# A change to a kernel

A Trainium2 kernel in raw Bass. Each change is traced through the code before it is run; then its result is given, and at the end why.

## The inputs

From the reference program:

~~~python
D_MODEL = 1024
BATCH = 1
SEQ = 512
DEPTH = 1
M_HEADS = 4
M_HEAD_DIM = 128
M_WIDTH = M_HEADS * M_HEAD_DIM
CONV_W = 4
CHUNK = 128
A_HEADS = 8
A_HEAD_DIM = 64
A_WIDTH = A_HEADS * A_HEAD_DIM
DIL_PATTERNS = ((128, 1), (512, 4), (2048, 16))
N_BUCKETS = 32
MAX_DISTANCE = 2048
MIX_WIDTH = M_WIDTH + A_WIDTH
IN_SIZES = (M_WIDTH, M_WIDTH, M_WIDTH, M_HEADS, M_HEADS, A_WIDTH, A_WIDTH, A_WIDTH)
IN_COLS = 3 * M_WIDTH + 2 * M_HEADS + 3 * A_WIDTH
PEER_HEADS = 8
N_KEYS = 128
N_EXPERTS = N_KEYS * N_KEYS
PEER_QDIM = 256
PEER_TOPK = 16
PEER_BLOCK = 128
EPS = 1e-6
DEPTH_2 = 2
CTX_LEN = 256
GRID_W = 64
N_MIXERS = 3
HEAD_DIM = 64
N_HEADS = D_MODEL // HEAD_DIM
N_KV_HEADS = max(1, N_HEADS // 4)
NA_WIN_H = 8
NA_WIN_W = 16
NA_QCOLS = 16
NA_KCOLS = NA_QCOLS + NA_WIN_W
SWA_RADIUS = 128
Q_BLOCK = 128
ROPE_THETA = 10000.0
D_FF = ((8 * D_MODEL // 3 + 127) // 128) * 128
CONV_W_2 = 3
RMS_EPS = 1e-6
NEG_INF = -1e30
N_LAYERS_NA = (DEPTH_2 + N_MIXERS - 1) // N_MIXERS
def setup_inputs(seed=0):
    out = dict(first_inputs(seed))
    for name, value in second_inputs(seed + 1).items():
        if name != "x":
            out[name + "_2"] = value
    return out
def setup_inputs(seed=0):
    import zlib
    import numpy as np
    out = dict(_drawn_inputs(seed))
    spreads = {}
    factors = {'norm1_g': 3.17,
     'conv_b': 4.444,
     'ig_b': 64.0,
     'mh_norm_g': 7.935,
     'skip_m': 8.0,
     'qn_g': 8.0,
     'kn_g': 8.0,
     'norm2_g': 8.0,
     'w_query': 4.022,
     'sub_keys1': 4.097,
     'sub_keys2': 4.085,
     'expert_u': 4.453,
     'expert_v': 4.028,
     'g_attn_2': 8.0,
     'g_ffn_2': 7.183,
     'na_g_q_2': 8.0,
     'na_g_k_2': 8.0,
     'na_rpb_2': 6.71,
     'swa_g_q_2': 8.0,
     'swa_g_k_2': 21.662,
     'swa_sink_2': 8.0,
     'ffn_conv_b_2': 7.74}
    for name, (base, spread) in spreads.items():
        noise = np.random.default_rng([zlib.crc32(name.encode()), seed]).standard_normal(out[name].shape)
        drawn = base * np.exp(spread * noise) if base else spread * noise
        out[name] = jnp.asarray(drawn.astype(out[name].dtype))
    for name, factor in factors.items():
        out[name] = (out[name] * factor).astype(out[name].dtype)
    return out
~~~

## The kernel

This version passes the check below. Parts that the changes do not touch are left out, as marked.

~~~python
import numpy as np
import concourse.bass as bass
from concourse import mybir
F32 = mybir.dt.float32
U32 = mybir.dt.uint32
FR = mybir.dt.float32r
ALU = mybir.AluOpType
ACT = mybir.ActivationFunctionType
AX_X = mybir.AxisListType.X
P = 128
BANK = 512
D = 1024
KD = D // P
SEQ = 512
CTX = 256
TOK = SEQ + CTX
TILES = SEQ // P
ALL_TILES = TOK // P
EPS = 1e-6
NEG = -1e30
RING = 4
M_HEADS = 4
CHUNKS = SEQ // P
UNITS = CHUNKS * M_HEADS
DIL_HEADS = 8
HEAD = 64
# ... lines 27 to 32 left out
KV_HEADS = 4
# ... lines 34 to 38 left out
FF_CHUNKS = D_FF // P
# ... lines 40 to 50 left out
    out, at = {}, 0
# ... lines 52 to 61 left out
BIG = H_HIGH + KD * TOK
H_LOW = 47064
FREE = BIG + 3 * KD * TOK
class Chain:
    def __init__(self, sem):
        self.sem, self.n = sem, 0
# ... lines 68 to 76 left out
        self.sem, self.base = sem, 0
    def at(self, n):
        return n + self.base
class Core:
    def __init__(self, nc):
# ... lines 82 to 87 left out
        self.weights_in = [Signal(nc.alloc_semaphore(f"weights_in{r}")) for r in range(RING)]
# ... lines 89 to 98 left out
        self.w_high, self.w_low, self.x_high, self.x_low = (self.shared(s) for s in ("w_high", "w_low", "x_high", "x_low"))
    def place(self, name, at, *shape, dtype=F32, rows=P):
        n = int(np.prod(shape))
        assert at + n <= SBUF_FLOATS, (name, at + n, SBUF_FLOATS)
        return self.nc.alloc_sbuf_tensor_at(name, [rows, *shape], dtype, offset=SBUF_START + 4 * at)
    def sem(self, name):
        return self.nc.alloc_semaphore(name)
    def shared(self, name):
        if name not in self.signals:
            self.signals[name] = Signal(self.nc.alloc_semaphore(name))
        return self.signals[name]
# ... lines 110 to 112 left out
        at, n = CONSTS[name]
# ... lines 114 to 129 left out
    def __init__(self, k, pieces, at=PICKS_AT, buffers=None, direct=1):
        k.names += 1
        self.k, self.nc, self.pieces, self.width, self.direct = k, k.nc, pieces, sum(n for _, n in pieces), direct
# ... lines 133 to 161 left out
    nc.tensor.matmul(bank, w_high, x_high, start=first, stop=False)
    nc.tensor.matmul(bank, w_high, x_low, start=False, stop=False)
    return nc.tensor.matmul(bank, w_low, x_high, start=False, stop=last)
class Ahead:
# ... lines 166 to 176 left out
        self.raw = [k.place(f"ahead_raw{k.names}_{r}", at, self.kp, P) for r, at in enumerate(raw_at)]
        self.high, self.low = ([k.place(f"ahead_{s}{k.names}_{r}", split_at[2 * i + r], self.kp, P, dtype=FR) for r in range(2)]
                               for i, s in enumerate(("high", "low")))
        self.loaded = [k.shared(f"ahead_in{r}") for r in range(self.n)]
        self.rounded, self.ready = k.shared("ahead_high"), k.shared("ahead_low")
        self.at = [s.base for s in self.loaded], self.rounded.base, self.ready.base
        for s, n in [(s, 16) for s in self.loaded] + [(s, self.n - self.first) for s in (self.rounded, self.ready)]:
            s.base += n
    def load(self, sp, split=0, last_runs=0):
        for r in list(range(self.first, self.n)) + list(range(self.first)):
            if self.left and self.left[r] is not None:
                sp.wait_ge(self.k.w_low.sem, split - self.left[r])
# ... lines 189 to 191 left out
            sp.dma_start(self.raw[r][:, :, :], source).then_inc(self.loaded[r].sem, 16)
    def round(self, act, r):
        act.wait_ge(self.loaded[r].sem, self.at[0][r] + 16)
        self.nc.scalar.activation(self.high[r][:, :, :], self.raw[r][:, :, :], ACT.Copy).then_inc(self.rounded.sem, 1)
    def subtract(self, pool, r):
# ... lines 197 to 201 left out
    def wait_exact(self, pe):
        pe.wait_ge(self.loaded[0].sem, self.at[0][0] + 16)
def product(k, block, w, n_chunks, k_chunks, pieces, high, low, at, epilogue, scalar=None, full=None, norm=None, parts=1,
# ... lines 205 to 209 left out
    raw = [k.place(f"w_raw{k.names}_{r}", at + r * kp * P, kp, P) for r in range(n_raw)]
# ... lines 211 to 214 left out
    w_high, w_low = (ahead.high, ahead.low) if ahead else (
# ... lines 216 to 219 left out
    width = sum(n for _, n in pieces)
# ... lines 221 to 226 left out
    def _(sp):
        if norm and norm.loads:
            norm.loads.x(sp)
        def load(it, r):
            sp.wait_ge(k.w_low.sem, k.w_low.at(it * RING + (r + 1)))
# ... lines 232 to 234 left out
            sp.dma_start(raw[r % n_raw][:, :, :], source).then_inc(k.weights_in[r % n_raw].sem, 16)
        if ahead:
            sp.wait_ge(k.w_low.sem, k.w_low.at(0))
        for r in range(done):
            sp.sem_inc(k.weights_in[r % n_raw].sem, 16)
        for r in range(done, RING):
            load(0, r)
            if r == 0:
                sp.wait_ge(k.weights_in[0].sem, k.weights_in[0].at(16))
# ... lines 244 to 258 left out
    def _(act):
# ... lines 260 to 263 left out
        def round_weights(it, r):
            act.wait_ge(k.weights_in[r % n_raw].sem, k.weights_in[r % n_raw].at(it * (16 * parts) + 16 * (r // n_raw + 1)))
            if not (isinstance(it, int) and it * RING + r < 2):
                act.wait_ge(k.product_done.sem, k.product_done.at((it * RING + (r - 1)) * n_pieces))
            nc.scalar.activation(w_high[r % 2][:, :, :], raw[r % n_raw][:, :, :], ACT.Copy).then_inc(k.w_high.sem, 1)
        if ahead:
            act.wait_ge(k.w_low.sem, k.w_low.at(0))
            act.sem_inc(k.w_high.sem, done)
        if norm:
            norm.squares(act)
            norm.factor(act)
            if not ahead:
                act.sem_inc(k.w_high.sem, 1)
# ... lines 277 to 280 left out
        elif full is not None:
            for c in range(k_chunks):
                nc.scalar.activation(high[:, c, 0:width], full[:, c, 0:width], ACT.Copy).then_inc(k.x_high.sem, 1)
# ... lines 284 to 325 left out
    def _(pool):
        def weights_low(it, r):
            pool.wait_ge(k.w_high.sem, k.w_high.at(it * RING + (r + 1)))
            nc.gpsimd.tensor_tensor(w_low[r % 2][:, :, :], raw[r % n_raw][:, :, :], w_high[r % 2][:, :, :].bitcast(F32), ALU.subtract
                                    ).then_inc(k.w_low.sem, 1)
# ... lines 331 to 338 left out
        pool.sem_inc(k.w_low.sem, n_raw + unsplit)
# ... lines 340 to 362 left out
    def _(pe):
        def chunk(it, r):
            pe.wait_ge(k.w_low.sem, k.w_low.at(it * RING + (n_raw + r + 1)))
# ... lines 366 to 376 left out
        def chunk_exact():
            if ahead:
                ahead.wait_exact(pe)
            else:
                pe.wait_ge(k.weights_in[0].sem, k.weights_in[0].at(16))
# ... lines 382 to 443 left out
class Modulation:
    def __init__(self, k, t, jobs, cond_at, at, small_at=None):
# ... lines 446 to 449 left out
        self.ring = [k.place(f"mod_w{k.names}_{r}", at + r * D, D) for r in range(MOD_RING)]
# ... lines 451 to 454 left out
    def block(self, i, it, r):
        first, step, _ = self.jobs[i]
        return it * (RING * step) + (first + r * step)
    def load(self, sp, it, r):
        n = len(self.jobs)
        for i in range(n):
            j = r * n + i
            sp.wait_ge(self.used.sem, self.used.at(it * (RING * n) + (j + 1)))
            sp.dma_start(self.ring[j % MOD_RING][:, :], self.w[self.block(i, it, r)]).then_inc(self.w_in[j % MOD_RING].sem, 16)
    def load_cond(self, act):
        act.dma_start(self.cond[:, :, :], self.c.rearrange("p (c d) -> p c d", d=D)).then_inc(self.cond_in.sem, 16)
# ... lines 466 to 472 left out
    def vector(self, dve, it, r):
        k, nc, n = self.k, self.nc, len(self.jobs)
        for i, (_, _, conds) in enumerate(self.jobs):
            j = r * n + i
            dve.wait_ge(self.w_in[j % MOD_RING].sem, self.w_in[j % MOD_RING].at(it * (16 * n) + 16 * (j // MOD_RING + 1)))
            for c in range(conds):
                ins = nc.vector.scalar_tensor_tensor(self.products[:, :], self.ring[j % MOD_RING][:, :], 1.0, self.cond[:, c, :], ALU.mult, ALU.mult,
# ... lines 480 to 500 left out
class Norm:
    def __init__(self, k, pieces, gain, shift=None, first=None, loads=None, v_context=None):
# ... lines 503 to 505 left out
        self.width = sum(n for _, n in pieces)
# ... lines 507 to 509 left out
        self.sq_ready, self.pair_ready, self.sum_ready, self.v_ready, self.y_ready, self.h_ready = (
            k.shared(f"norm_{x}") for x in ("sq_ready", "pair_ready", "sum_ready", "v_ready", "y_ready", "h_ready"))
# ... lines 512 to 525 left out
    def scalar(self, act):
# ... lines 527 to 534 left out
        for c in range(KD):
            act.wait_ge(self.exact_ready.sem, self.exact_ready.at(c + 1))
            nc.scalar.activation(k.h_high[:, c, 0:self.width], self.h[:, c, 0:self.width], ACT.Copy).then_inc(k.x_high.sem, 1)
# ... lines 538 to 549 left out
    def vector(self, dve):
# ... lines 551 to 562 left out
        for i, (t0, n) in enumerate(pieces[0:1] if self.v_context is not None else pieces):
            ins = nc.vector.tensor_scalar(self.v[:, t0:t0 + n], k.psum[:, i, 0:n], 1.0 / D, EPS, ALU.mult, ALU.add)
# ... lines 565 to 573 left out
        for c in range(KD):
            dve.wait_ge(k.x_high.sem, k.x_high.at(c + 1))
            nc.vector.tensor_tensor(k.h_low[:, c, 0:w], self.h[:, c, 0:w], k.h_high[:, c, 0:w].bitcast(F32), ALU.subtract).then_inc(k.x_low.sem, 1)
    def count(self):
        if self.loads:
            for s, n in [(self.sq_ready, KD), (self.pair_ready, KD // 2)] + [(s, 16) for s in self.loads.x_in]:
                s.base += n
        if self.shift is not None:
# ... lines 582 to 592 stand in the diff
    steps = [(b, c) for b in range(n_blocks) for c in range(KD)]
    with nc.Block() as block:
# ... lines 595 to 603 stand in the diff
                x.sync_last(sp)
        @block.gpsimd
        def _(pool):
            for x in beside:
                x.gpsimd(pool)
# ... lines 609 to 618 stand in the diff
                if s + RING - 1 < len(steps):
                    round_rows(s + RING - 1)
                if c == KD - 1:
                    for i in range(tiles):
                        act.wait_ge(k.product_done.sem, k.product_done.at(s * tiles + i + 1))
                        for place, n0, n in out(b, i):
                            ins = nc.scalar.activation(place, k.psum[:, (b * tiles + i) % n_banks, n0:n0 + n], ACT.Copy)
                        ins.then_inc(taken.sem, 1)
                for x in beside:
# ... lines 628 to 641 stand in the diff
                    job = b * tiles + i
                    if c == 0 and job >= n_banks:
                        pe.wait_ge(taken.sem, taken.at(job - n_banks + 1))
                    t = slice(i * P, (i + 1) * P)
                    split_product(nc, k.psum[:, job % n_banks, 0:width], k.h_high[:, c, t], k.h_low[:, c, t], high[s % RING][:, 0:width], low[s % RING][:, 0:width],
                                  c == 0, c == KD - 1).then_inc(k.product_done.sem, 1)
# ... lines 648 to 654 stand in the diff
    taken.base += n_blocks * tiles
    for x in beside:
        x.count()
class First:
    def __init__(self, k):
        self.pT = k.place("projT", BIG, 16, SEQ)
        self.v_aug = k.place("v_aug", 24576, UNITS, P + 1)
        self.va = k.place("va", 26640, CHUNKS, BANK)
# ... lines 663 to 667 left out
FIRST_ROWS_AT, FIRST_WIDTH = 28800, (2 * BANK + 2 * M_HEADS) // 3
DIL_TAB_AT = 41896
class Cell:
    def __init__(self, k, t, f):
        self.k, self.nc, self.t, self.f = k, k.nc, t, f
        at = PICKS_AT
# ... lines 674 to 714 left out
    def sync_last(self, sp):
        pass
    def gpsimd(self, pool):
        pass
    def scalar(self, act, s):
        nc, f = self.nc, self.f
        if s - 1 in self.QK:
# ... lines 722 to 724 left out
            if i % 2 == 0:
                nc.scalar.activation(self.q_of(h), self.k.psum[:, 5, :], ACT.Copy).then_inc(self.qk_taken, 1)
            else:
                nc.scalar.activation(self.kT[:, 2 * h:2 * h + 2, :], self.k.psum[:, 5, :].rearrange("p (a b) -> p a b", b=CTX), ACT.Copy, scale=M_SCALE).then_inc(self.qk_taken, 1)
# ... lines 729 to 743 left out
        if s == 21:
            act.wait_ge(self.rows_turned, 1)
            nc.scalar.activation(self.cols[:, 0:3, :].rearrange("p a u -> p (a u)"), self.turned[:, 0:3 * UNITS], ACT.Exp)
            nc.scalar.activation(self.cols[:, 3, :], self.turned[:, 3 * UNITS:4 * UNITS], ACT.Copy).then_inc(self.cols_ready, 1)
# ... lines 748 to 788 left out
    def vector(self, dve, s):
# ... lines 790 to 815 left out
        if s == 10:
            dve.wait_ge(self.soft_ready, 1)
            nc.vector.tensor_tensor(self.lf[:, :], self.lf[:, :], self.soft[:, :], ALU.subtract).then_inc(self.lf_ready, 1)
# ... lines 819 to 825 left out
        if s == 16:
# ... lines 827 to 834 left out
            nc.vector.tensor_tensor(self.decay_line[:, :], self.m_line[:, 0:UNITS], self.t_line[:, :], ALU.subtract).then_inc(self.line_ready, 1)
        if s == 19:
# ... lines 837 to 843 left out
            nc.vector.tensor_tensor(self.leastT[:, :], self.lowT[:, :], self.bT[:, :], ALU.subtract).then_inc(self.rows_ready, 1)
# ... lines 845 to 855 left out
def stage_mlstm(k, f, cell):
# ... lines 857 to 861 left out
    at = FIRST_ROWS_AT + 3 * RING * FIRST_WIDTH + M_HEADS * SEQ
    sT = k.place("m_sT", at, UNITS, P)
    square = k.place("m_square", at + UNITS * P, UNITS, P)
    den, mean, y, work = (k.place("m_" + x, at + 2 * UNITS * P + i * UNITS, UNITS) for i, x in enumerate(("den", "mean", "y", "work")))
    (carried, first_state, states_ready, spread, weighted, scored, products_ready, num_summed, num_taken, squared, mean_ready, y_ready, h_ready, h_turned) = (
        k.sem("m_" + s) for s in ("carried", "first_state", "states_ready", "spread", "weighted", "scored", "products_ready", "num_summed", "num_taken",
# ... lines 868 to 877 left out
    with nc.Block() as block:
        @block.tensor
        def _(pe):
            def keys(n):
# ... lines 882 to 888 left out
                mm.then_inc(spread, 1)
# ... lines 890 to 922 left out
        def _(act):
            def weigh(n):
                act.wait_ge(spread, n + 1)
# ... lines 926 to 935 left out
            def root(g):
                c = slice(groups[g][0] * M_HEADS, groups[g][1] * M_HEADS)
                act.wait_ge(mean_ready, g + 1)
                k.act(act, nc.scalar.activation(y[:, c], mean[:, c], ACT.Ln))
                nc.scalar.activation(y[:, c], y[:, c], ACT.Exp, scale=-0.5).then_inc(y_ready, 1)
            act.wait_ge(carried, 1)
            nc.scalar.activation(state[:, 0, 0:3, :], ps[:, 0, 0:3 * W1].rearrange("p (h d) -> p h d", d=W1), ACT.Copy)
            nc.scalar.activation(state[:, 0, 3, :], carry(3), ACT.Copy).then_inc(first_state, 1)
# ... lines 944 to 953 left out
        def _(dve):
# ... lines 955 to 967 left out
            def mean_of(g):
# ... lines 969 to 977 left out
                nc.vector.tensor_scalar(mean[:, c], mean[:, c], 1.0 / P, EPS, ALU.mult, ALU.add).then_inc(mean_ready, 1)
# ... lines 979 to 1020 left out
HEADS_AT_ONCE = 32
GROUP = 4
class HeadNorm:
# ... lines 1024 to 1026 left out
        self.width = max(sum(n for _, n in pieces) for _, pieces, _ in jobs)
# ... lines 1028 to 1035 left out
        self.squared_act, self.squared_dve, self.summed, self.mean_ready, self.y_ready, self.y_done, self.y_out, self.scaled = (
            k.shared("head_norm_" + s) for s in ("squared", "y_split", "summed", "v_ready", "y_ready", "y_rounded", "spread_loaded", "scaled"))
        self.spread_in = [k.shared(f"chunk_in{i}") for i in range(n_slots)]
    def squared(self, j):
        x, pieces, _ = self.jobs[j]
# ... lines 1041 to 1044 left out
    def sync(self, sp, s):
        if s == self.out_at:
            sp.wait_ge(self.y_done.sem, self.y_done.at(1))
            sp.dma_start(self.rows.ap(), self.y[:, :]).then_inc(self.y_out.sem, 16)
        if s == self.out_at + 1:
            sp.wait_ge(self.y_out.sem, self.y_out.at(16))
# ... lines 1051 to 1058 left out
    def spread(self, sp, j):
        if j >= self.n_slots:
            sp.wait_ge(self.scaled.sem, self.scaled.at(j - self.n_slots + 1))
        w = sum(n for _, n in self.jobs[j][1])
        for half in range(2):
            row = HEADS_AT_ONCE * (j % GROUP) + 2 * (j // GROUP) + half
            sp.dma_start(self.slots[j % self.n_slots][half * HEAD:(half + 1) * HEAD, 0:w], bass.AP(self.rows, row * self.width, [[0, HEAD], [1, w]])
                         ).then_inc(self.spread_in[j % self.n_slots].sem, 16)
# ... lines 1067 to 1127 left out
class DilatedTable:
    LENGTH = SEQ + P
    def __init__(self, k, t, tab, at):
# ... lines 1131 to 1135 left out
        self.tables_in, self.rel_ready, self.line_summed, self.line_ready, self.line_out, self.skew_out, self.skew_in = (k.shared("table_" + s).sem for s in (
# ... lines 1137 to 1186 left out
        self.tiles = self.n_keys // P
def stage_attention(k, name, pairs, scores_at, turned_at, stat_at, then, then_at, sink=None, table=None, then_after=0):
# ... lines 1189 to 1205 left out
    with nc.Block() as block:
# ... lines 1207 to 1310 left out
        def _(act):
# ... lines 1312 to 1316 left out
            def copy(w, half):
# ... lines 1318 to 1320 left out
                nc.scalar.activation(pT[:, buf_T(w, half), 0:pairs[w].n_keys], turned_tiles[:, 0:pairs[w].n_keys], ACT.Copy).then_inc(copied.sem, 1)
            def store(w):
                if pairs[w].stores:
                    act.wait_ge(summed.sem, summed.at(2 * w + 2))
                for to, source in pairs[w].stores:
                    nc.scalar.activation(to, source, ACT.Copy).then_inc(stored.sem, 1)
# ... lines 1327 to 1376 left out
def first_block(k, t, upto=99):
# ... lines 1378 to 1382 left out
    width = FIRST_WIDTH
    def parts(b, i):
        at = 0
        for place, n in ((f.gates[:, i, :], 2 * M_HEADS), *((f.v_aug[:, i * M_HEADS + h, 0:P], P) for h in range(M_HEADS)), (f.va[:, i, :], BANK)):
# ... lines 1387 to 1401 left out
    with k.nc.Block() as block:
        high, low = k.place("mix_high", BIG, KD, SEQ, dtype=FR), k.place("mix_low", BIG + KD * SEQ, KD, SEQ, dtype=FR)
# ... lines 1404 to 1432 left out
class Values:
    def __init__(self, k, t, f):
        self.k, self.nc, self.f = k, k.nc, f
        at = BIG
# ... lines 1437 to 1468 left out
    def round_v(self, act, r):
        self.nc.scalar.activation(self.v_high[r % 4][:, :], self.v_raw[r % 4][:, :], ACT.Copy).then_inc(self.v_high_ready, 1)
    def subtract_v(self, pool, r):
        self.nc.gpsimd.tensor_tensor(self.v_low[r % 4][:, :], self.v_raw[r % 4][:, :], self.v_high[r % 4][:, :].bitcast(F32), ALU.subtract).then_inc(self.v_split, 1)
def stage_pick(k, t, f, early, values):
# ... lines 1474 to 1476 left out
    at = BIG
# ... lines 1478 to 1496 left out
    at = max(at, BIG + 2 * N_KEYS * GATE_TOK)
# ... lines 1498 to 1528 left out
    with nc.Block() as block:
# ... lines 1530 to 1600 left out
        def _(pe):
# ... lines 1602 to 1608 left out
            def spread(it, g):
                pe.wait_ge(hot_ready, it * per_tile + (g + 1))
                pe.wait_ge(taken, it * per_tile + (g + 1))
                for j in range(group):
                    mm = nc.tensor.matmul(k.psum[:, g % 4, j * P:(j + 1) * P], hot1[g % 2][:, j, :], hot2[g % 2][:, j, :], start=True, stop=True)
                mm.then_inc(summed, 1)
# ... lines 1615 to 1652 left out
        def _(act):
            def round_u(c0, r):
# ... lines 1655 to 1657 left out
                nc.scalar.activation(u_high[r % 2][:, :, :], u_raw[r % 2][:, :, :], ACT.Copy).then_inc(u_high_ready, 1)
# ... lines 1659 to 1666 left out
            def take_gates(it, g):
# ... lines 1668 to 1672 left out
                nc.scalar.activation(o, k.psum[:, g % 4, :].rearrange("p (t c) -> p t c", c=N_KEYS), ACT.Copy).then_inc(taken, 1)
# ... lines 1674 to 1702 left out
        def _(dve):
# ... lines 1704 to 1711 left out
            with dve.Fori(0, TILES) as it:
# ... lines 1713 to 1724 left out
                nc.vector.tensor_tensor(weight, top[:, :, :], top[:, :, 0:1].to_broadcast([P, PEER_HEADS, TOPK]), ALU.subtract).then_inc(shifted, 1)
# ... lines 1726 to 1777 left out
def stage_values(k, b, then):
# ... lines 1779 to 1785 left out
    def loaded(it, r):
# ... lines 1787 to 1790 left out
    with nc.Block() as block:
# ... lines 1792 to 1808 left out
        def _(act):
            def pair_of(it, q, more=True):
                for r in range(q * pair, (q + 1) * pair):
                    act.wait_ge(gated, it * 8 + (4 + r + 1))
                    nc.scalar.activation(a_high[r % 4][:, :], a_full[r % 4][:, :], ACT.Copy).then_inc(a_high_ready, 1)
                if more:
                    for r in range((q + 1) * pair, (q + 2) * pair):
                        act.wait_ge(b.v_in[r % 4], loaded(it, r))
# ... lines 1817 to 1830 left out
        def _(pool):
            def subtract(it, r):
# ... lines 1833 to 1860 left out
        def _(dve):
            dve.sem_inc(gated, 4)
            dve.sem_inc(x_added, KD)
            def prepare(it, q):
                for r in range(q * pair, (q + 1) * pair):
                    dve.wait_ge(b.p_in[r % 4], loaded(it, r))
                    dve.wait_ge(b.g_in[q % 2], g_loaded(it, q))
                    nc.vector.tensor_tensor(by_gate(a_full[r % 4]), by_gate(p_slot[r % 4]), g_pair[q % 2][:, :, r % pair, :], ALU.mult).then_inc(gated, 1)
                for r in range(q * pair, (q + 1) * pair):
                    dve.wait_ge(a_high_ready, it * 8 + (r + 1))
                    nc.vector.tensor_tensor(a_low[r % 4][:, :], a_full[r % 4][:, :], a_high[r % 4][:, :].bitcast(F32), ALU.subtract).then_inc(a_split, 1)
# ... lines 1872 to 1914 left out
class NaTable:
    GROUPS = ((0, 2), (2, 4), (4, 8), (8, NA_HEADS))
    PAIRS = ALL_TILES
    def __init__(self, k, t, tab):
        self.k, self.nc, self.rows, self.tab = k, k.nc, t["rpb_rows"], tab
        self.loaded = [k.sem(f"na_table_in{i}") for i in range(len(self.GROUPS))]
        self.cleared, self.masked = k.sem("na_table_cleared"), k.sem("na_heads_masked")
    def load(self, sp, g):
        for h in range(*self.GROUPS[g]):
            for half in range(2):
                row = bass.AP(self.rows.tensor, h * RPB_H * GRID_W * P + GRID_W - 1, [[P - 1, GRID_W], [GRID_W * P, RPB_H], [1, GRID_W]])
                sp.dma_start(self.tab[half * HEAD:(half + 1) * HEAD, h, half:half + RPB_H, :], row).then_inc(self.loaded[g], 16)
# ... lines 1927 to 1933 left out
    def mask(self, pool, h):
        window = self.k.const("window").unsqueeze(1).to_broadcast([P, RPB_H + 1, GRID_W])
        g = [h < end for _, end in self.GROUPS].index(True)
        pool.wait_ge(self.loaded[g], 32 * (self.GROUPS[g][1] - self.GROUPS[g][0]))
        self.nc.gpsimd.tensor_tensor(self.tab[:, h, :, :], window, self.tab[:, h, :, :], ALU.subtract).then_inc(self.masked, 1)
# ... lines 1939 to 1942 left out
    def sync_last(self, sp):
        pass
    def scalar(self, act, s):
        pass
    def tensor(self, pe, s):
        pass
    def vector(self, dve, s):
        pass
# ... lines 1951 to 1954 left out
    def beside(self, pool, w):
# ... lines 1956 to 1958 left out
    def count(self):
        pass
NA_O_AT, NA_O_SPLIT = BIG + KD * TOK, FREE
def na_layer(k, t, layer, ahead):
    b = Layer(k, layer)
    both = PIECES
    with k.nc.Block() as block:
        product(k, block, t["na_qk"], 2 * KD, KD, both, k.h_high, k.h_low, FREE,
                copy_to(k, lambda it, r, i: one(b.qk, it * RING + r, *both[i]), both), norm=modulated_norm(k, layer, "g_attn", 0, both, k.v_context[:, :]),
                side=Modulation(k, t, ((MODS, 1, 2), (MODS + 2 * KD, 1, 1)), 28672, 28672 + 2 * D, 38912),
                split_at=NA_QK_SPLIT, ahead=ahead)
    tab = k.place("na_tab", FREE, NA_HEADS, RPB_H + 1, GRID_W)
    table = NaTable(k, t, tab)
    rows_at = FREE + 2 * (RPB_H + 1) * GRID_W + 5 * TOK
    heads = HeadNorm(k, "na_norm", [(x[:, c, :], both, k.par(g)) for c in range(KD) for x, g in ((b.q, "na_gq"), (b.key, "na_gk"))], rows_at - 5 * TOK, rows_at - TOK, PICKS_AT, 4,
                     period=1, sum_after=0, mean_at=4, factor_at=5, out_at=10, per_read=3, scale_at=9, per_step=3, queries=k.par("na_gq"))
    stage_rows(k, t["na_v"], 2, BANK, ALL_TILES, lambda n, i: [(b.v[:, i, n * BANK:(n + 1) * BANK], 0, BANK)], rows_at, (table, heads), 6)
    pairs = []
    for g in range(NA_HEADS // 2):
        context = [(b.key[h, g, SEQ:TOK], CTX) for h in HALVES]
        for i in range(ALL_TILES):
# ... lines 1980 to 1985 left out
            elif i == ALL_TILES - 1:
# ... lines 1987 to 1991 left out
    ahead = Ahead(k, t["na_o"], KD, FREE + RING * D, NA_O_SPLIT)
    behind = FREE + NA_HEADS * (RPB_H + 1) * GRID_W
    stage_attention(k, "na", pairs, [H_HIGH + i * TOK for i in range(4)] + [behind, behind + TOK], H_HIGH + 4 * TOK, PICKS_AT, ahead, (34, 40), table=table,
                    then_after=3 * ALL_TILES)
    up_ahead = Ahead(k, t[f"ffn_up{layer}"], KD, H_LOW, FFN_SPLITS[layer], exact=True)
    with k.nc.Block() as block:
        high, low = split_of_q(k, "na", layer)
        product(k, block, t["na_o"], KD, KD, both, high, low, NA_O_AT, add_to_x(k, lambda c, i: mod_col(k, layer, 2, c, i), both), full=b.q, sums=Squares(k, both),
                side=Modulation(k, t, ((4 * KD, 1, 2), (MODS + 4 * KD, 1, 1)), NA_O_AT + RING * D, NA_O_AT + RING * D + 2 * D, FREE - 2 * D),
# ... lines 2001 to 2004 left out
SWA_SPLIT, SWA_O_SPLIT = FREE - 40, FREE + 10 * TOK
SWA_AT = SWA_SPLIT + RING * D
SWA_K_SPLIT = SWA_AT + RING * D
ROPE_AT = BIG + (KD + KV_HEADS) * TOK
SWA_WIDTH = KV_HEADS * HEAD
SWA_V_AT = SWA_SPLIT - ALL_TILES * SWA_WIDTH
class Rotary:
    def __init__(self, k, t, layer, b, ahead):
        self.k, self.nc, self.t, self.layer, self.b, self.ahead = k, k.nc, t, layer, b, ahead
        self.n_keys, self.n = KV_HEADS, KV_HEADS + KD
        self.raw = [k.place(f"swa_raw{r}", SWA_AT + r * D, KD, P) for r in range(RING)]
# ... lines 2016 to 2018 left out
        self.slots = [k.place(f"swa_slot{r}", slots_at + r * TOK, TOK) for r in range(GROUP)]
        self.y = k.place("swa_y", slots_at + GROUP * TOK, TOK)
        self.v, self.u = (k.place(f"swa_{x}", SWA_K_SPLIT + GROUP * SEQ + i * TOK, TOK) for i, x in enumerate("vu"))
        self.squares = [k.place(f"swa_squares{r}", SWA_K_SPLIT + r * SEQ, SEQ) for r in range(GROUP)]
        self.factors = [self.nc.dram_tensor(f"swa_factors{g}", (P, TOK), F32) for g in range(3)]
# ... lines 2024 to 2030 stand in the diff
        return PIECES if n < self.n_keys else LATENT
    def width(self, n):
        return TOK if n < self.n_keys else SEQ
    def place(self, n):
        return self.b.key[:, n, :] if n < self.n_keys else self.b.q[:, n - self.n_keys, :]
# ... lines 2036 to 2045 left out
    def swap(self, sp, n):
        sp.wait_ge(self.taken.sem, self.taken.at(n + 1))
        if n >= GROUP:
            sp.wait_ge(self.rotated.sem, self.rotated.at(n - GROUP + 1))
        half = HEAD // 2
        for to in range(0, P, half):
            source = to + half if to // half % 2 == 0 else to - half
            sp.dma_start(self.swapped[n % GROUP][to:to + half, :], self.place(n)[source:source + half, 0:SEQ]).then_inc(self.swap_in[n % GROUP].sem, 16)
    def factors_out(self, sp, g):
        sp.wait_ge(self.y_done.sem, self.y_done.at(g + 1))
        sp.dma_start(self.factors[g].ap(), self.y[:, :]).then_inc(self.y_out.sem, 16)
    def spread(self, sp, g):
        sp.wait_ge(self.y_out.sem, self.y_out.at(16 * (g + 1)))
        for j in range(GROUP):
            n = GROUP * g + j
            if g:
                sp.wait_ge(self.scaled.sem, self.scaled.at(n - GROUP + 1))
            for h in range(2):
                sp.dma_start(self.slots[j][h * HEAD:(h + 1) * HEAD, 0:self.width(n)], bass.AP(self.factors[g], (HEADS_AT_ONCE * j + h) * TOK, [[0, HEAD], [1, self.width(n)]])
                             ).then_inc(self.spread_in[j].sem, 16)
    def take(self, act, n):
# ... lines 2067 to 2071 left out
        for (t0, m), bank in zip(self.pieces(n), self.banks(n)):
            ins = nc.scalar.activation(self.square_slot(n)[:, t0:t0 + m], bank, ACT.Square)
        ins.then_inc(self.squared.sem, 1)
        for (t0, m), bank in zip(self.pieces(n), self.banks(n)):
            ins = nc.scalar.activation(self.place(n)[:, t0:t0 + m], bank, ACT.Copy, scale=gain)
        ins.then_inc(self.taken.sem, 1)
# ... lines 2078 to 2083 stand in the diff
        pe.wait_ge(self.squared.sem, self.squared.at(GROUP * (g + 1)))
        pe.wait_ge(self.taken.sem, self.taken.at(self.n_keys))
        heads = self.k.const("heads")[:, HEADS_AT_ONCE - 2:2 * HEADS_AT_ONCE - 2]
        for (t0, m), bank in zip(self.pieces(GROUP * g), self.sum_banks(g)):
            for j in range(GROUP):
                mm = self.nc.tensor.matmul(bank[HEADS_AT_ONCE * j:HEADS_AT_ONCE * (j + 1), :], heads, self.square_slot(GROUP * g + j)[:, t0:t0 + m], start=True, stop=True)
        mm.then_inc(self.summed.sem, 1)
    def mean(self, dve, g):
        dve.wait_ge(self.summed.sem, self.summed.at(g + 1))
        for (t0, m), bank in zip(self.pieces(GROUP * g), self.sum_banks(g)):
            ins = self.nc.vector.tensor_scalar(self.v[:, t0:t0 + m], bank, 1.0 / HEAD, EPS, ALU.mult, ALU.add)
        ins.then_inc(self.mean_ready.sem, 1)
    def refine(self, dve, g):
        w = self.width(GROUP * g)
        dve.wait_ge(self.y_ready.sem, self.y_ready.at(g + 1))
        newton(self.k, dve, self.y[:, 0:w], self.v[:, 0:w], self.u[:, 0:w])
        dve.sem_inc(self.y_done.sem, 1)
    def rotate(self, dve, n):
        nc, V = self.nc, self.k.dve
        x, other = self.place(n)[:, 0:SEQ], self.swapped[n % GROUP][:, :]
        if n == 0:
            dve.wait_ge(self.rope_in.sem, self.rope_in.at(16))
        dve.wait_ge(self.swap_in[n % GROUP].sem, self.swap_in[n % GROUP].at(64 * (n // GROUP + 1)))
        nc.vector.tensor_tensor(other, other, self.rope[:, 1, :], ALU.mult)
        V(dve, nc.vector.tensor_tensor(x, x, self.rope[:, 0, :], ALU.mult))
        nc.vector.tensor_tensor(x, x, other, ALU.add).then_inc(self.rotated.sem, 1)
# ... lines 2110 to 2115 left out
    def products(self):
        k, nc, ahead, n_all = self.k, self.nc, self.ahead, self.n
        norm = modulated_norm(k, self.layer, "g_attn", 0, PIECES)
        w_high, w_low = ahead.high, ahead.low
        loads = lambda n: k.weights_in[n % RING].at(16 * len(range(2 + (n - 2) % RING, n + 1, RING)))
        with nc.Block() as block:
            @block.sync
            def _(sp):
                def load(n):
                    if n >= 2 + RING:
                        sp.wait_ge(k.w_low.sem, k.w_low.at(n - RING + 1))
                    source = self.t["swa_k"][n] if n < self.n_keys else self.t["swa_q"][n - self.n_keys]
                    sp.dma_start(self.raw[n % RING][:, :, :], source.rearrange("p (k n) -> p k n", n=P)).then_inc(k.weights_in[n % RING].sem, 16)
                for n in range(2, 2 + RING):
                    load(n)
                sp.dma_start(self.rope[:, :, :], self.t["rope"]).then_inc(self.rope_in.sem, 16)
                for n in range(4):
                    load(n + 6)
                    self.swap(sp, n)
                for n in range(4, 6):
                    load(n + 6)
                    self.swap(sp, n)
                self.swap(sp, 6)
# ... lines 2139 to 2149 stand in the diff
                    act.wait_ge(k.weights_in[n % RING].sem, loads(n))
                    act.wait_ge(k.product_done.sem, self.done(n - 2))
                    nc.scalar.activation(w_high[n % 2][:, :, :], self.raw[n % RING][:, :, :], ACT.Copy).then_inc(k.w_high.sem, 1)
                act.sem_inc(k.w_high.sem, 2)
                norm.factor(act)
                norm.scalar(act)
                for n in range(n_all):
# ... lines 2157 to 2159 left out
                    if n == 5:
                        self.root(act, 0)
                    if n == 9:
                        self.root(act, 1)
            @block.gpsimd
            def _(pool):
                ahead.wait(pool)
                pool.sem_inc(k.w_low.sem, 2)
                for n in range(2, n_all):
                    pool.wait_ge(k.w_high.sem, k.w_high.at(n + 1))
                    nc.gpsimd.tensor_tensor(w_low[n % 2][:, :, :], self.raw[n % RING][:, :, :], w_high[n % 2][:, :, :].bitcast(F32), ALU.subtract).then_inc(k.w_low.sem, 1)
            @block.tensor
            def _(pe):
                ahead.wait_exact(pe)
                for bank, (t0, m) in zip(self.banks(0), PIECES):
                    for c in range(KD):
                        norm.wait_exact(pe, c)
                        mm = nc.tensor.matmul(bank, ahead.raw[0][:, c, :], norm.h[:, c, t0:t0 + m], start=(c == 0), stop=(c == KD - 1))
                mm.then_inc(k.product_done.sem, 1)
                for n in range(1, n_all):
                    pe.wait_ge(k.w_low.sem, k.w_low.at(n + 1))
# ... lines 2181 to 2183 left out
                    for bank, (t0, m) in zip(self.banks(n), self.pieces(n)):
                        for c in range(KD):
                            pe.wait_ge(k.x_low.sem, k.x_low.at(c + 1))
                            mm = split_product(nc, bank, w_high[n % 2][:, c, :], w_low[n % 2][:, c, :], k.h_high[:, c, t0:t0 + m], k.h_low[:, c, t0:t0 + m],
                                               c == 0, c == KD - 1)
                    mm.then_inc(k.product_done.sem, 1)
                    if n == 4:
                        self.sum(pe, 0)
                    if n == 8:
                        self.sum(pe, 1)
            @block.vector
            def _(dve):
                negate_scale(k, dve, k.par("swa_gq"))
                norm.vector(dve)
                for n in range(4):
                    self.rotate(dve, n)
                self.mean(dve, 0)
                self.rotate(dve, 4)
                self.refine(dve, 0)
                self.rotate(dve, 5)
                self.rotate(dve, 6)
                for n in range(4):
                    self.scale(dve, n)
                self.rotate(dve, 7)
                self.mean(dve, 1)
                self.rotate(dve, 8)
                self.refine(dve, 1)
                self.rotate(dve, 9)
        for r in range(RING):
            k.weights_in[r].base += 16 * len(range(2 + (r - 2) % RING, n_all, RING))
        k.product_done.base += n_all
        k.w_high.base += n_all
        k.w_low.base += n_all
        k.x_high.base += KD
# ... lines 2218 to 2249 stand in the diff
            for n in range(8, 12):
                self.scale(dve, n)
    def count(self):
        for s, n in ((self.taken, self.n), (self.squared, self.n), (self.summed, 3), (self.mean_ready, 3), (self.y_ready, 3), (self.y_done, 3), (self.y_out, 48),
                     (self.scaled, self.n), (self.rotated, self.n), (self.rope_in, 16)):
# ... lines 2255 to 2257 left out
        for s in self.spread_in:
            s.base += 32 * self.n // GROUP
def swa_layer(k, t, layer, ahead):
    b = Layer(k, layer)
    both = PIECES
# ... lines 2263 to 2269 stand in the diff
        for qc in range(per):
            for i in range(TILES):
                lo, hi = max(0, i - 1), min(TILES, i + 2)
                m = (hi - lo) * P
                y = (lo - (i - 1)) * P
# ... lines 2275 to 2281 left out
    stage_attention(k, "swa", pairs, [FREE + i * TOK for i in range(6)], FREE + 6 * TOK, PICKS_AT, ahead, (24, 28), sink=k.par("sink", 0, NA_HEADS))
    up_ahead = Ahead(k, t[f"ffn_up{layer}"], KD, H_LOW, FFN_SPLITS[layer], exact=True)
    with k.nc.Block() as block:
        high, low = split_of_q(k, "swa", layer)
        product(k, block, t["swa_o"], KD, KD, LATENT, high, low, NA_O_AT, add_to_x(k, lambda c, i: mod_col(k, layer, 2, c, i), LATENT), full=b.q,
                side=Modulation(k, t, ((MODS + 5 * KD, 1, 1),), NA_O_AT + RING * D, NA_O_AT + RING * D + 2 * D, FREE - 2 * D),
                sums=Squares(k, LATENT), split_at=SWA_O_SPLIT, ahead=ahead, then=up_ahead)
    return up_ahead
FFN_RAW = (H_LOW - 2 * RING * D, BIG + (FF_CHUNKS + 4) * SEQ)
FFN_SPLITS = tuple(at + RING * D for at in FFN_RAW)
DOWN_SIZE = D_FF // 2
DOWN_SPLIT = H_LOW - 4 * DOWN_SIZE
HOLE_CHUNK = 4
# ... lines 2295 to 2304 left out
def conv_ffn(k, t, layer, pieces, ahead):
    nc = k.nc
    width = sum(n for _, n in pieces)
    act_T = k.place(f"ffn_act{layer}", BIG, FF_CHUNKS, width)
    at = BIG + FF_CHUNKS * width
    conv = k.place(f"ffn_conv{layer}", at, 2, 2, width)
    conv_done, silu_done = k.shared("ffn_conv_done"), k.shared("ffn_silu_done")
# ... lines 2312 to 2336 left out
    if last:
        down_ahead = Ahead(k, t[name], FF_CHUNKS, FFN_SPLITS[layer] + RING * D, DOWN_SPLIT, 2)
# ... lines 2339 to 2345 left out
    low = k.place(f"ffn_low{layer}", BIG, FF_CHUNKS, width, dtype=FR)
    if last:
        high, next_ahead, sums = k.place(f"ffn_high{layer}", FFN_RAW[layer], FF_CHUNKS, width, dtype=FR), None, None
    else:
        high = Split(k.place("ffn_high_first", at, HOLE_CHUNK, width, dtype=FR), HOLE_CHUNK,
# ... lines 2351 to 2353 left out
    with nc.Block() as block:
        product(k, block, t[name], KD, FF_CHUNKS, pieces, high, low, H_HIGH if last else DOWN_RAW,
# ... lines 2356 to 2378 left out
def constants():
    f = np.float32
    p, x = np.arange(P)[:, None], np.arange(P)[None, :]
    parts = dict(
        ident=p == x, tri=p <= x, ones=np.ones((P, P)), iota=np.broadcast_to(x, (P, P)),
        heads=np.arange(HEAD)[None] == HEADS_AT_ONCE - 2 + p // HEAD, window=outside_window(), swap=p == (x // HEAD) * HEAD + (x % HEAD + HEAD // 2) % HEAD,
# ... lines 2385 to 2397 left out
    spread = np.arange(HEADS_AT_ONCE)[:, None, None] == 2 * np.arange(HEADS_AT_ONCE // 2)[None, :, None] + p.T[None] // HEAD
# ... lines 2399 to 2422 left out
    at = 3 * mw + 2 * M_HEADS
# ... lines 2424 to 2469 left out
~~~

## The check

Each version is built for the chip and then run in the instruction-level simulator with its race detector on. The run must end, and the outputs must be finite and agree with the reference within bounds. A version can fail by a data race, a semaphore race, a deadlock, NaN or inf, wrong values, a read of memory that it has not written, or a refusal by the build. The simulator fills memory that was never written with NaN and refuses most reads of bytes that still belong to an earlier tile. The race detector takes semaphore waits and drains, with what follows from them, as order. Queue order serves between TensorE's matmuls and transposes, except in the row-tile case below; on another engine it does not order a compute instruction's write after an earlier compute instruction's read, whatever the distance. It also counts as data races, when nothing orders them, two engines on one PSUM bank and 32-partition quadrant, reads included; two matmuls from different row tiles of one tiling mode into one bank and quadrant; and two Pool instructions in which different Q7 cores both read or both write the same 16 partitions, the cores being counted from each operand's start partition. A wait on an engine's compute instruction covers its earlier compute instructions. Most reads of SBUF or PSUM bytes last written under another tensor's name are refused, padding included.

## Change 1, to the kernel above

~~~diff
--- before.py
+++ after.py
@@ -582,11 +582,14 @@
             self.exact_ready.base += KD
         for s, n in ((self.sum_ready, 1), (self.v_ready, 1), (self.y_ready, 1), (self.h_ready, KD)):
             s.base += n
-def stage_rows(k, w, n_blocks, width, tiles, out, at, beside=(), n_banks=8, step=BANK):
+LOW_LEAD = 2
+def stage_rows(k, w, n_blocks, width, tiles, out, at, beside=(), n_banks=8, step=BANK, loaded=None, loaded_raw=()):
+    n_loaded, lead = len(loaded_raw), LOW_LEAD if loaded else 0
     nc = k.nc
     k.names += 1
     assert width <= step
-    raw = [k.place(f"rows_w{k.names}_{r}", at + r * step, step) for r in range(RING)]
+    ring = [k.place(f"rows_w{k.names}_{r}", at + r * step, step) for r in range(RING)]
+    raw = lambda s: loaded_raw[s] if s < n_loaded else ring[s % RING][:, 0:width]
     high, low = ([k.place(f"rows_{s}{k.names}_{r}", at + (RING * i + r) * step, step, dtype=FR) for r in range(RING)]
                  for i, s in ((1, "high"), (2, "low")))
     taken = k.shared("rows_taken")
@@ -595,9 +598,10 @@
         @block.sync
         def _(sp):
             for s, (b, c) in enumerate(steps):
-                if s >= RING:
-                    sp.wait_ge(k.w_low.sem, k.w_low.at(s - RING + 1))
-                sp.dma_start(raw[s % RING][:, 0:width], w[b][:, c * width:(c + 1) * width]).then_inc(k.weights_in[s % RING].sem, 16)
+                if s >= n_loaded:
+                    if s >= n_loaded + RING:
+                        sp.wait_ge(k.w_low.sem, k.w_low.at(s - RING + 1))
+                    sp.dma_start(raw(s), w[b][:, c * width:(c + 1) * width]).then_inc(k.weights_in[s % RING].sem, 16)
                 for x in beside:
                     x.sync(sp, s)
             for x in beside:
@@ -609,10 +613,13 @@
         @block.scalar
         def _(act):
             def round_rows(s):
-                act.wait_ge(k.weights_in[s % RING].sem, k.weights_in[s % RING].at(16 * (s // RING + 1)))
+                if s < n_loaded:
+                    act.wait_ge(loaded.sem, loaded.at(16))
+                else:
+                    act.wait_ge(k.weights_in[s % RING].sem, k.weights_in[s % RING].at(16 * ((s - n_loaded) // RING + 1)))
                 if s >= RING:
                     act.wait_ge(k.product_done.sem, k.product_done.at((s - RING + 1) * tiles))
-                nc.scalar.activation(high[s % RING][:, 0:width], raw[s % RING][:, 0:width], ACT.Copy).then_inc(k.w_high.sem, 1)
+                nc.scalar.activation(high[s % RING][:, 0:width], raw(s), ACT.Copy).then_inc(k.w_high.sem, 1)
             for s in range(RING - 1):
                 round_rows(s)
             for s, (b, c) in enumerate(steps):
@@ -628,14 +635,22 @@
                     x.scalar(act, s)
         @block.vector
         def _(dve):
+            def subtract_rows(s):
+                dve.wait_ge(k.w_high.sem, k.w_high.at(s + 1))
+                nc.vector.tensor_tensor(low[s % RING][:, 0:width], raw(s), high[s % RING][:, 0:width].bitcast(F32), ALU.subtract
+                                        ).then_inc(k.w_low.sem, 1)
+            for s in range(lead):
+                subtract_rows(s)
             for s, (b, c) in enumerate(steps):
-                dve.wait_ge(k.w_high.sem, k.w_high.at(s + 1))
-                nc.vector.tensor_tensor(low[s % RING][:, 0:width], raw[s % RING][:, 0:width], high[s % RING][:, 0:width].bitcast(F32), ALU.subtract
-                                        ).then_inc(k.w_low.sem, 1)
+                if s + lead < len(steps):
+                    subtract_rows(s + lead)
                 for x in beside:
                     x.vector(dve, s)
         @block.tensor
         def _(pe):
+            if loaded:
+                for x in beside:
+                    x.tensor_first(pe)
             for s, (b, c) in enumerate(steps):
                 pe.wait_ge(k.w_low.sem, k.w_low.at(s + 1))
                 for i in range(tiles):
@@ -648,7 +663,9 @@
                 for x in beside:
                     x.tensor(pe, s)
     for r in range(RING):
-        k.weights_in[r].base += 16 * len(range(r, len(steps), RING))
+        k.weights_in[r].base += 16 * len(range(r + n_loaded, len(steps), RING))
+    if loaded:
+        loaded.base += 16
     k.product_done.base += len(steps) * tiles
     k.w_high.base += len(steps)
     k.w_low.base += len(steps)
@@ -2024,7 +2041,8 @@
         self.taken = k.bank_read
         self.squared, self.summed, self.mean_ready, self.y_ready, self.y_done, self.y_out, self.scaled, self.rotated = (
             k.shared("head_norm_" + s) for s in ("squared", "summed", "v_ready", "y_ready", "y_rounded", "spread_loaded", "scaled", "y_split"))
-        self.rope_in = k.shared("table_in")
+        self.rope_in, self.rows_in = k.shared("table_in"), k.shared("rows_ahead_in")
+        self.rows_raw = k.place("swa_rows_ahead", SWA_AT, 2 * D)
         self.swap_in = [k.shared(f"chunk_in{r}") for r in range(GROUP)]
         self.spread_in = [k.shared(f"chunk_in{GROUP + r}") for r in range(GROUP)]
     def pieces(self, n):
@@ -2078,6 +2096,8 @@
     def root(self, act, g):
         w = self.width(GROUP * g)
         act.wait_ge(self.mean_ready.sem, self.mean_ready.at(g + 1))
+        if g:
+            act.wait_ge(self.y_out.sem, self.y_out.at(16 * g))
         self.k.act(act, self.nc.scalar.activation(self.y[:, 0:w], self.v[:, 0:w], ACT.Ln))
         self.nc.scalar.activation(self.y[:, 0:w], self.y[:, 0:w], ACT.Exp, scale=-0.5).then_inc(self.y_ready.sem, 1)
     def sum(self, pe, g):
@@ -2139,11 +2159,12 @@
                 self.factors_out(sp, 0)
                 self.swap(sp, 7)
                 self.spread(sp, 0)
-                for n in range(8, 10):
-                    self.swap(sp, n)
+                self.swap(sp, 8)
+                sp.wait_ge(k.w_low.sem, k.w_low.at(2 * RING + 2))
+                sp.dma_start(self.rows_raw[:, :], self.t["swa_v"][0]).then_inc(self.rows_in.sem, 16)
+                self.swap(sp, 9)
+                self.swap(sp, 10)
                 self.factors_out(sp, 1)
-                self.swap(sp, 10)
-                self.spread(sp, 1)
             @block.scalar
             def _(act):
                 def round_weights(n):
@@ -2218,32 +2239,34 @@
         k.x_low.base += KD
         norm.count()
     def sync(self, sp, s):
-        if s == 3:
-            self.swap(sp, self.n - 1)
+        if s == 0:
+            self.spread(sp, 1)
     def sync_last(self, sp):
         self.factors_out(sp, 2)
         self.spread(sp, 2)
     def gpsimd(self, pool):
         pass
     def scalar(self, act, s):
+        if s == 0:
+            self.root(act, 2)
         if s == 1:
-            self.root(act, 2)
+            self.swap(act, self.n - 1)
+    def tensor_first(self, pe):
+        self.sum(pe, 2)
     def tensor(self, pe, s):
-        if s == 0:
-            self.sum(pe, 2)
+        pass
     def vector(self, dve, s):
         if s == 0:
+            self.mean(dve, 2)
             self.rotate(dve, 10)
-        if s == 2:
-            self.mean(dve, 2)
+        if s == 1:
+            self.refine(dve, 2)
         if s == 3:
+            self.rotate(dve, 11)
+        if s == 4:
             self.scale(dve, 4)
             self.scale(dve, 5)
-        if s == 4:
-            self.refine(dve, 2)
         if s == 5:
-            self.rotate(dve, 11)
-        if s == 6:
             self.scale(dve, 6)
             self.scale(dve, 7)
         if s == KD - 1:
@@ -2263,7 +2286,8 @@
     v = k.place("swa_v_rows", SWA_V_AT, ALL_TILES, SWA_WIDTH)
     rotary = Rotary(k, t, layer, b, ahead)
     rotary.products()
-    stage_rows(k, t["swa_v"], 1, SWA_WIDTH, ALL_TILES, lambda n, i: [(v[:, i, :], 0, SWA_WIDTH)], FREE, (rotary,), 6)
+    stage_rows(k, t["swa_v"], 1, SWA_WIDTH, ALL_TILES, lambda n, i: [(v[:, i, :], 0, SWA_WIDTH)], SWA_AT + D, (rotary,), 6, SWA_WIDTH, rotary.rows_in,
+               [rotary.rows_raw[:, c * SWA_WIDTH:(c + 1) * SWA_WIDTH] for c in range(KD)])
     per = 2
     pairs = []
     for g in range(KV_HEADS):
~~~

### Trace

1. The hunks in order.
 - `stage_rows` gains `loaded`, `loaded_raw`, `n_loaded`, `lead`; `raw` becomes a function and the old list is `ring`.
 - Sync skips loads for `s < n_loaded`.
 - `round_rows` waits on `loaded` for loaded steps.
 - DVE runs `subtract_rows` with a lead of 2; PE calls `tensor_first`.
 - `weights_in` bases change and `loaded.base += 16`.
 - Rotary gains `rows_in` and `rows_raw` (2*D floats at `SWA_AT`).
 - `root` waits on `y_out` for g>0.
 - The products sync stream gets the rows DMA; swap 10 precedes `factors_out(1)`; `spread(1)` leaves.
 - Side work: `spread(1)` goes to sync s=0, `root(2)` to s=0, swap 11 to ACT s=1, `sum(2)` first, and mean, refine, rotate and scale get new steps.
 - The call uses `SWA_AT + D` and step 256.

2. Other callers have `n_loaded = 0`, `lead = 0`. The load guard becomes `s >= RING`, the round wait `16*(s//RING+1)`, the base `range(r, len, RING)`. These equal the old expressions. `tensor_first` is skipped there, so `NaTable` and `Cell` need no such method.

3. Addresses relative to `SWA_AT`. `swa_raw0..3` cover 0-4095. `rows_raw` covers 0-2047, over raw0 and raw1. `ring` is at 1024-2047; no step writes or reads it, since all 8 steps are loaded. `high` is 2048-3071 and `low` is 3072-4095. `SWA_K_SPLIT` begins at 4096, where `squares` start, so the end is exact. There are 8 slices of 256, 2048 columns, the full width of `rows_raw`.

4. Does the early DMA overwrite live weights? raw0 serves n=4, 8 and raw1 serves n=5, 9. The guard is `k.w_low.at(2 * RING + 2)` = 10. Pool adds 2 and then one for each n from 2, so 10 means n=9 was subtracted. That subtract waited for w_high 10, so ACT had also read raw1. The last readers of both slots are covered. Steps 10 and 11 use raw2 and raw3, which the DMA leaves alone.

5. Who writes `rows_raw` before it is read? This DMA, under that name, raising `rows_in` by 16. ACT waits `loaded.at(16)` for every loaded step; DVE waits w_high s+1, which follows that. `base` is raised only after the stage is traced. Closed.

6. Can the new SP wait deadlock? w_low 10 needs rounding 9, which needs load 9, issued in the second iteration group (`load(n + 6)` with n=3), and product 7. Swap 8 wants taken 9 and rotated 5; swap 9 rotated 6; swap 10 taken 11 and rotated 7 (rotate of n=6). DVE performs rotates 5 and 6 before scales 0-3, and those need only `spread(0)`, already issued. ACT `root(1)` wants mean 1, which follows rotate 7; swap 7 precedes the new wait. Refine 1 wants rotate 8 and thus swap 8, also earlier. `factors_out(1)` wants refine 1, which needs no later SP instruction; rotate 9 uses swap 9. No cycle. The exact placement of ACT's rounding calls (2157-2159) is left out.

7. `y` reuse. `root(1)` now waits y_out 16, and `factors_out(0)` stands before swap 7. `root(2)` waits 32, from `factors_out(1)` issued in the products block. A third write-out needs y_done 3, after `root(2)` and `refine(2)`, and the second needs y_done 2, after `root(1)` and `refine(1)`, so no other increment can meet either wait.

8. `spread(1)` in the rows stage waits y_out 32 and scaled 1..4. Scales 0-3 were in the products block. Slots are thus free, and scale 4 at DVE s=4 has its source DMA issued at SP s=0. `spread(2)` wants scaled 5..8, met by scales at s=4 and s=5, while scales 8-11 run at s=7. The lines of `scale` are left out.

9. Rows engine trips. ACT rounds 0, 1, 2, then s=0 rounds 3 and runs `root(2)`. That wants mean_ready 3. DVE subtracts 0, 1, then 2 (w_high 3, already raised), then `mean(2)`, which wants summed 3 from PE's `tensor_first`. That wants squared 12 and taken 4, raised by products-block takes. It resolves. At s=1 ACT round 4 waits product_done 6, and PE step 0 needs only w_low 1. DVE s=1 subtracts 3 and refines after y_ready 3.

10. Does the lead of 2 overwrite `low` too soon? `subtract_rows(4)` writes low[0]. It waits w_high 5; ACT's round 4 waited product_done for all six tiles of step 0. The last, `subtract_rows(7)`, writes low[3]; round 7 waited 24, the end of step 3. high[s%4] is likewise free, since those products came after w_low and therefore after the earlier subtract. The `s + lead < 8` guard yields eight subtracts.

11. Swap 11 on ACT. A plain SBUF copy from ACT is HWDGE, which the Trainium skill's DMA page allows. Waits: taken 12 and rotated 8, so rotate 7 no longer uses swapped[3]. Rotate 7 had waited for the full 128 of that slot's semaphore, so no swap-7 increments are outstanding. Rotate 11 at DVE s=3 waits 64*3 = 192. ACT reaches s=1 after step 0's products, and the subtracts of 4 and 5 depend on rounds at ACT s=1 and s=2, both without DVE s=3. No cycle.

12. PSUM. Rows use banks 0-5 and one job each. `sum_banks(2)` is left out. Earlier `sum(2)` ran after step 0 had opened all six accumulations, which a start=True there would have ruined, so its bank lies outside 0-5. `mean(2)` therefore reads a bank apart from PE's row writes, and summed 3 orders it after the sum. The PSUM page's bank × quadrant rule is met.

13. `v` and `u`. `mean(2)` overwrites `v`, last read by `root(1)` and `refine(1)`. Both ended in the products block, and refine 1 waited y_ready 2. The rotate after it touches q, swapped and rope only. `refine(2)` overwrites `y` only after root 2, which had seen y_out 32.

14. Slot placement is partly unprinted. Slots and `y` were already live beside all four `swa_raw` during `spread(0)`, and the new rows buffers stay within those four, so they meet nothing new. Raw2 and raw3, where `high` and `low` now lie, end with Pool's n=10 and n=11; PE's products of those steps and the takes wait for them, and squared 12 follows. ACT's first round comes after its own take of n=11, so that round is ordered behind both reads; DVE's first write follows w_high.

15. Weighing: the riskiest new access is the rows DMA into raw0 and raw1 while the products still run, and `sp.wait_ge(k.w_low.sem, k.w_low.at(2 * RING + 2))` closes it. Next is ACT's swap 11, closed by rotated 8. No fault was found; the remaining doubt lies in unprinted `scale`, `take` and slot lines. The forecast is a pass.

Verdict before the run: it passes the check (chance of passing: 86 in 100).

### Result

The version passed the check.

## Why change 1 passed

A near version failed with a data race:

~~~text
RaceCondition: Single-core race (core 0)
WRITE(swa_y_16121) without proper synchronization with prior op READ(swa_y_16121) that updates head_norm_spread_loaded to 64, but this WRITE only waited on head_norm_spread_loaded >= 48. The prior op is SDMA packets on HWDGE queue of SP (qSPDynamicHW) engines 0,1,2,3,4,5,6,7,8,9,10,11,12,13,14,15 (#914 on engine 0).
Prior Instruction I-16230 :  SP DMACopy wait:S[head_norm_y_rounded]>=4 out=[dt.float32@swa_factors1_set:[[768, 128], [1, 768]]] in=[dt.float32@swa_y_16121_set:[[768, 128], [1, 768]]] queue=qSPDynamicHW mode=Copy oob_is_err=True cce_op=AluOpType.bypass single_packet=False ant_dge_precooked=True  update:S[head_norm_spread_loaded]+=16
[cut]
~~~

From that version to this one:

~~~diff
--- before.py
+++ after.py
@@ -2097,4 +2097,6 @@
         w = self.width(GROUP * g)
         act.wait_ge(self.mean_ready.sem, self.mean_ready.at(g + 1))
+        if g:
+            act.wait_ge(self.y_out.sem, self.y_out.at(16 * g))
         self.k.act(act, self.nc.scalar.activation(self.y[:, 0:w], self.v[:, 0:w], ACT.Ln))
         self.nc.scalar.activation(self.y[:, 0:w], self.y[:, 0:w], ACT.Exp, scale=-0.5).then_inc(self.y_ready.sem, 1)
~~~

The easiest place to break was the one-buffer `self.y`. `factors_out(sp, 1)` reads it by DMA, and `root(act, 2)` overwrites it. In the kernel before the change, `self.spread(sp, 1)` stood last in the products block's SP stream. Its `sp.wait_ge(self.y_out.sem, self.y_out.at(16 * (g + 1)))` therefore ended the write-out before the rows block began. The change moves `spread(1)` into `sync` at s=0 and `root(2)` up to ACT s=0, so that order is gone.

The near version shows the result. I-16230 writes `swa_factors1` from `swa_y` and raises `head_norm_spread_loaded` to 64, while the later WRITE of `swa_y` had waited only for 48. With 32 as base, 48 is `factors_out(0)` and 64 is `factors_out(1)`. The 48 likely reached ACT through `spread(0)`, `scale` and `mean(1)`. The writing instruction is cut from the message; it is likely the Ln in `root(2)`.

The line that differs, `act.wait_ge(self.y_out.sem, self.y_out.at(16 * g))`, waits for at(32) = 64 when g is 2. The deciding rule is in the message and agrees with the Trainium skill's DMA page: a count short of the DMA's full completion count does not order a later access, and block order did not supply the full count.

On a chip. No chip run of this version is shown, and a pass in the simulator leaves that open.

The trace in hindsight. Step 7 decided it: `root(2)` waits for y_out 32, raised by `factors_out(1)`, and step 13 uses the same fact for `refine(2)`. Step 15 ranked the rows DMA and swap 11 as riskiest and did not name this wait, which the near version shows to be needed. Steps 6, 8, 12 and 14 rested partly on left-out lines: ACT's rounding and take order, `scale`, `sum_banks(2)` and the slot addresses. The pass settles these doubts for this checker: no deadlock, no bank conflict and no buffer overlap was reported.

To carry over. When a semaphore wait is moved into a later block, list the buffers whose reuse it ordered on other engines. Check that each overwriter now waits for the full count of the DMA that reads the buffer.
